# A change to a kernel

A Trainium2 kernel in Tile for eight cores. Each change is traced through the code before it is run; then its result is given, and at the end why.

## The inputs

From the reference program:

~~~python
D_MODEL = 1024
BATCH = 1
SEQ = 1024
DEPTH = 2
N_MIXERS = 2
N_LRU_LAYERS = (DEPTH + 1) // 2
N_SB_LAYERS = DEPTH // 2
LRU_HEADS = max(4, D_MODEL // 64)
LRU_BLOCK = max(16, (((4 * D_MODEL) // 3) // LRU_HEADS) // 16 * 16)
LRU_WIDTH = LRU_HEADS * LRU_BLOCK
LRU_C = 8.0
CONV_WIDTH = 4
SB_HEAD_DIM = 64
SB_HEADS = max(4, D_MODEL // SB_HEAD_DIM)
SB_WIDTH = SB_HEADS * SB_HEAD_DIM
Q_BLOCK = 128
RMS_EPS = 1e-6
kernel_name = "hybrid_rglru_stickbreaking_trunk"
_drawn_inputs = setup_float32
def setup_float32(seed: int = 0) -> dict:
    key = jax.random.key(0)
    ks = jax.random.split(key, 12)
    f32 = jnp.float32
    x = jax.random.normal(ks[0], (BATCH, SEQ, D_MODEL), f32)
    norm_g = 1.0 + 0.02 * jax.random.normal(ks[1], (DEPTH, D_MODEL), f32)
    final_norm_g = 1.0 + 0.02 * jax.random.normal(ks[2], (D_MODEL,), f32)
    lru_w_in = jax.random.normal(ks[3], (N_LRU_LAYERS, D_MODEL, 2 * LRU_WIDTH), f32) * D_MODEL ** -0.5
    lru_conv_w = jax.random.normal(ks[4], (N_LRU_LAYERS, CONV_WIDTH, LRU_WIDTH), f32) * CONV_WIDTH ** -0.5
    lru_conv_b = 0.01 * jax.random.normal(ks[5], (N_LRU_LAYERS, LRU_WIDTH), f32)
    lru_w_gates = jax.random.normal(ks[6], (N_LRU_LAYERS, LRU_HEADS, LRU_BLOCK, 2 * LRU_BLOCK), f32) * LRU_BLOCK ** -0.5
    lru_b_gates = 0.01 * jax.random.normal(ks[7], (N_LRU_LAYERS, LRU_HEADS, 2 * LRU_BLOCK), f32)
    u = jax.random.uniform(ks[8], (N_LRU_LAYERS, LRU_WIDTH), f32, minval=0.9, maxval=0.999)
    a0 = u ** (1.0 / LRU_C)
    lru_lambda = jnp.log(a0) - jnp.log1p(-a0)
    lru_w_out = jax.random.normal(ks[9], (N_LRU_LAYERS, LRU_WIDTH, D_MODEL), f32) * LRU_WIDTH ** -0.5
    sb_w_in = jax.random.normal(ks[10], (N_SB_LAYERS, D_MODEL, 4 * SB_WIDTH), f32) * D_MODEL ** -0.5
    sb_w_out = jax.random.normal(ks[11], (N_SB_LAYERS, SB_WIDTH, D_MODEL), f32) * SB_WIDTH ** -0.5
    return {"x": x, "norm_g": norm_g, "final_norm_g": final_norm_g,
            "lru_w_in": lru_w_in, "lru_conv_w": lru_conv_w, "lru_conv_b": lru_conv_b,
            "lru_w_gates": lru_w_gates, "lru_b_gates": lru_b_gates, "lru_lambda": lru_lambda,
            "lru_w_out": lru_w_out, "sb_w_in": sb_w_in, "sb_w_out": sb_w_out}
def setup_float32(seed=0):
    import zlib
    import numpy as np
    out = dict(_drawn_inputs(seed))
    spreads = {}
    factors = {'norm_g': 3.594, 'final_norm_g': 2.784, 'lru_b_gates': 8.0}
    for name, (base, spread) in spreads.items():
        noise = np.random.default_rng([zlib.crc32(name.encode()), seed]).standard_normal(out[name].shape)
        drawn = base * np.exp(spread * noise) if base else spread * noise
        out[name] = __import__('jax').numpy.asarray(drawn.astype(out[name].dtype))
    for name, factor in factors.items():
        out[name] = (out[name] * factor).astype(out[name].dtype)
    return out
def setup_inputs():
    return {k: jnp.asarray(v).astype(jnp.bfloat16) for k, v in setup_float32(0).items()}
~~~

## The kernel

This version passes the check below.

~~~python
from concourse import mybir
import concourse.bass as bass
BF = mybir.dt.bfloat16
F32 = mybir.dt.float32
AF = mybir.ActivationFunctionType
OP = mybir.AluOpType
GROUPS = [list(range(8))]
ALL = ("core_a", "core_b", "hbm")
EPS = 1e-6
BIG = 30000.0
def input_shard_spec():
    return {
        "lru_conv_w": (None, None, ALL),
        "lru_conv_b": (None, ALL),
        "lru_w_gates": (None, ALL, None, None),
        "lru_b_gates": (None, ALL, None),
        "lru_lambda": (None, ALL),
    }
def kernel(tc, ins, outs):
    nc = tc.nc
    V, S, G, T, SY = nc.vector, nc.scalar, nc.gpsimd, nc.tensor, nc.sync
    out = outs[0][0]
    x = ins["x"][0]
    from contextlib import ExitStack
    es = ExitStack()
    with es:
        wp = es.enter_context(tc.sbuf_pool(name="wp", bufs=1))
        wo1 = wp.tile([128, 10, 1024], BF, name="wo1")
        wo2 = wp.tile([128, 8, 1024], BF, name="wo2")
        sbw = wp.tile([128, 8, 512], BF, name="sbw")
        sbr = sbw
        h2T = wp.tile([128, 8, 8, 128], BF, name="h2T")
        xown = wp.tile([128, 1024], BF, name="xown")
        x2 = wp.tile([128, 1024], F32, name="x2")
        fg = wp.tile([128, 1024], BF, name="fg")
        ident = wp.tile([128, 128], BF, name="ident")
        identf = wp.tile([128, 128], F32, name="identf")
        negtri = wp.tile([128, 128], BF, name="negtri")
        selw = wp.tile([128, 255], BF, name="selw")
        ygr = wp.tile([128, 2, 5, 128], BF, name="ygr")
        ogr = wp.tile([128, 8, 128], BF, name="ogr")
        kA = wp.tile([128, 2, 1024], BF, name="kA")
        qA = wp.tile([128, 2, 1024], BF, name="qA")
        mhalf = wp.tile([128, 8], F32, name="mhalf")
        stat2 = wp.tile([128, 8], F32, name="stat2")
        prm = wp.tile([128, 28], F32, name="prm")
        prmb = wp.tile([128, 28], BF, name="prmb")
        lru = ExitStack()
        lp = lru.enter_context(tc.sbuf_pool(name="lp", bufs=1))
        pst = lru.enter_context(tc.psum_pool(name="pst", bufs=2))
        psm = lru.enter_context(tc.psum_pool(name="psm", bufs=6))
        xs = [lp.tile([128, 1024], BF, name=f"x{i}") for i in range(8)]
        xT = [lp.tile([128, 8, 512], BF, name=f"xT{i}") for i in range(2)]
        wir = [lp.tile([128, 8, 160], BF, name=f"wir{i}") for i in range(2)]
        rstdB = [lp.tile([128, 512], F32, name=f"rstdB{i}") for i in range(2)]
        xbs = [lp.tile([80, 1040], BF, name=f"xbs{i}") for i in range(2)]
        xc = [lp.tile([96, 1024], BF, name=f"xc{i}") for i in range(2)]
        wg = lp.tile([96, 2, 160], BF, name="wg")
        praw = [lp.tile([n, 128], BF, name=f"praw{i}") for i, n in enumerate((8, 12, 8))]
        L = lp.tile([80, 2], F32, name="L")
        m4L = lp.tile([80, 2], F32, name="m4L")
        p2L = lp.tile([80, 2], F32, name="p2L")
        diag = lp.tile([80, 8, 80], BF, name="diag")
        ssq = [lp.tile([128, 4], F32, name=f"ssq{i}") for i in range(2)]
        rs = [lp.tile([128, 4], F32, name=f"rs{i}") for i in range(2)]
        yg = [lp.tile([80, 8, 128], BF, name=f"yg{i}") for i in range(2)]
        junk = lp.tile([128, 512], BF, name="junk")
        sqj = lp.tile([128, 1024], BF, name="sqj")
        def quad(name, dt):
            return [[lp.tile([80, 512], dt, name=f"{name}{h}{f}") for f in range(2)] for h in range(2)]
        thr, thi, av = quad("thr", F32), quad("thi", BF), quad("av", F32)
        Wv = thr
        gs, thg, sg, p1, qq = quad("gs", BF), quad("thg", BF), quad("sg", BF), quad("p1", BF), quad("qq", BF)
        hh = quad("hh", BF)
        def warm(n):
            pw = psm.tile([128, 512], F32, name="pw", tag="m")
            for _ in range(n):
                T.matmul(pw[:], lhsT=junk[:, 0:128], rhs=junk[:], start=True, stop=True)
        ms = ExitStack()
        ms.enter_context(tc.manual_schedule())
        V.memset(ident[:], 1.0)
        V.memset(praw[1][:], 0.0)
        V.memset(junk[:], 0.0)
        for i in range(8):
            SY.dma_start(out=xs[i][:], in_=x[128 * i:128 * i + 128, :])
        pid = G.partition_id()
        S.dma_start(out=praw[0][:], in_=ins["norm_g"][0].rearrange("(k p) -> k p", p=128))
        S.dma_start(out=praw[1][0:8, 0:80], in_=ins["lru_conv_w"][0].rearrange("k (h p) -> (k h) p", p=80))
        S.dma_start(out=praw[1][8:10, 0:80], in_=ins["lru_conv_b"][0].rearrange("(h p) -> h p", p=80))
        S.dma_start(out=praw[1][10:12, 0:80], in_=ins["lru_lambda"][0].rearrange("(h p) -> h p", p=80))
        G.affine_select(out=ident[:], in_=ident[:], pattern=[[1, 128]], base=0, channel_multiplier=-1,
                        compare_op=OP.is_equal, fill=0.0)
        def load_wi(p):
            G.dma_start(out=wir[p][:], in_=ins["lru_w_in"][0][:, bass.ds(pid * 160 + 1280 * p, 160)].rearrange("(k p) c -> p k c", p=128))
        load_wi(0)
        SY.dma_start(out=praw[2][:], in_=ins["norm_g"][1].rearrange("(k p) -> k p", p=128))
        SY.dma_start(out=wg[0:80], in_=ins["lru_w_gates"][0].rearrange("h i o -> i h o"))
        SY.dma_start(out=wg[80:81], in_=ins["lru_b_gates"][0].unsqueeze(0))
        for R in range(8):
            SY.dma_start(out=wo1[16 * R:16 * R + 16],
                         in_=ins["lru_w_out"][0][R * 160:R * 160 + 160].rearrange("(b a) d -> a b d", a=16))
        G.memset(mhalf[:], -0.5)
        G.memset(xc[0][64:96], 1.0)
        G.memset(xc[1][64:96], 1.0)
        load_wi(1)
        G.dma_start(out=xown[:], in_=x[bass.ds(pid * 128, 128), :])
        for w in range(4):
            G.dma_start(out=sbr[:, :, 128 * w:128 * w + 128],
                        in_=ins["sb_w_in"][0][:, bass.ds(pid * 128 + 1024 * w, 128)].rearrange("(k p) c -> p k c", p=128))
        SY.dma_start(out=wo2[:], in_=ins["sb_w_out"][0].rearrange("(k p) d -> p k d", p=128))
        SY.dma_start(out=fg[:], in_=ins["final_norm_g"][:].unsqueeze(0).to_broadcast([128, 1024]))
        V.tensor_copy(identf[:], ident[:])
        V.memset(xbs[0][:, 0:3], 0.0)
        V.memset(xbs[1][:, 0:3], 0.0)
        V.memset(qA[:], 0.0)
        V.memset(selw[:], 0.0)
        V.memset(selw[:, 127:128], 1.0)
        V.memset(negtri[:], -1.0)
        warm(5)
        def rsqrt(dst, src, n):
            V.tensor_scalar(out=src, in0=src, scalar1=1.0 / 1024.0, scalar2=EPS, op0=OP.mult, op1=OP.add)
            G.tensor_tensor(out=dst, in0=src, in1=mhalf[:, 0:n], op=OP.pow)
        def SQ(i):
            S.activation(sqj[:], xs[i][:], AF.Square, accum_out=ssq[i // 4][:, i % 4:i % 4 + 1])
        def TR(i):
            pt = pst.tile([128, 8, 128], BF, name="pt")
            for k in range(8):
                T.transpose(pt[:, k], xs[i][:, 128 * k:128 * k + 128], ident[:])
            V.tensor_copy(xT[i // 4][:, :, 128 * (i % 4):128 * (i % 4) + 128], pt[:])
        def BC(hf):
            pb = psm.tile([128, 512], F32, name="pb", tag="m")
            for i in range(4):
                T.matmul(pb[:, 128 * i:128 * i + 128], lhsT=rs[hf][:, i:i + 1].to_broadcast([128, 128]),
                         rhs=identf[:], start=True, stop=True)
            V.tensor_copy(rstdB[hf][:], pb[:])
        def inproj(p, h, hf):
            ps = psm.tile([80, 512], F32, name="ps", tag="m")
            for k in range(8):
                T.matmul(ps[:], lhsT=wir[p][:, k, 80 * h:80 * h + 80], rhs=xT[hf][:, k], start=(k == 0), stop=(k == 7))
            return ps
        def XBE(ps, h, f):
            V.tensor_tensor(out=xbs[h][:, 3 + 512 * f:3 + 512 * f + 512], in0=ps[:], in1=rstdB[f][0:80], op=OP.mult)
        def CONV(h, f):
            pc = psm.tile([80, 512], F32, name="pc", tag="m")
            for k in range(4):
                T.matmul(pc[:], lhsT=diag[:, 2 * k + h], rhs=xbs[h][:, 512 * f + k:512 * f + k + 512], start=(k == 0), stop=(k == 3))
            V.tensor_scalar(out=xc[h][0:80, 512 * f:512 * f + 512], in0=pc[:], scalar1=prm[0:80, 16 + h:17 + h], scalar2=None, op0=OP.add)
        def GATES(h, f):
            t = slice(512 * f, 512 * f + 512)
            pr = psm.tile([80, 512], F32, name="pr", tag="m")
            T.matmul(pr[:], lhsT=wg[0:81, h, 0:80], rhs=xc[h][0:81, t], start=True, stop=True)
            pi = psm.tile([80, 512], F32, name="pi", tag="m")
            T.matmul(pi[:], lhsT=wg[0:81, h, 80:160], rhs=xc[h][0:81, t], start=True, stop=True)
            S.activation(thr[h][f][:], pr[:], AF.Tanh, scale=0.5)
            S.activation(thi[h][f][:], pi[:], AF.Tanh, scale=0.5)
            S.activation(av[h][f][:], thr[h][f][:], AF.Exp, scale=m4L[:, h:h + 1], bias=m4L[:, h:h + 1])
            S.activation(Wv[h][f][:], thr[h][f][:], AF.Tanh, scale=p2L[:, h:h + 1], bias=p2L[:, h:h + 1])
            G.tensor_scalar(out=thi[h][f][:], in0=thi[h][f][:], scalar1=1.0, scalar2=1.0, op0=OP.mult, op1=OP.add)
            G.tensor_tensor(out=p1[h][f][:], in0=thi[h][f][:], in1=xc[h][0:80, t], op=OP.mult)
        def SQRT(h, f):
            S.activation(Wv[h][f][:], Wv[h][f][:], AF.Sqrt, scale=1.0 / 16.0)
        def SCAN(h, f):
            V.scalar_tensor_tensor(out=qq[h][f][:], in0=av[h][f][:], scalar=1.0, in1=Wv[h][f][:], op0=OP.add, op1=OP.mult)
            V.tensor_tensor(out=qq[h][f][:], in0=p1[h][f][:], in1=qq[h][f][:], op=OP.mult)
            V.tensor_tensor_scan(out=hh[h][f][:], data0=av[h][f][:], data1=qq[h][f][:],
                                 initial=(0.0 if f == 0 else hh[h][0][:, 511:512]), op0=OP.mult, op1=OP.add)
        def GATE(h, f):
            pg = inproj(1, h, f)
            V.tensor_tensor(out=gs[h][f][:], in0=pg[:], in1=rstdB[f][0:80], op=OP.mult)
            S.activation(thg[h][f][:], gs[h][f][:], AF.Tanh, scale=0.5)
        def SG(h, f, eng):
            if eng is G:
                G.tensor_scalar(out=thg[h][f][:], in0=thg[h][f][:], scalar1=1.0, scalar2=1.0, op0=OP.mult, op1=OP.add)
                G.tensor_tensor(out=sg[h][f][:], in0=thg[h][f][:], in1=gs[h][f][:], op=OP.mult)
            else:
                V.scalar_tensor_tensor(out=sg[h][f][:], in0=thg[h][f][:], scalar=1.0, in1=gs[h][f][:], op0=OP.add, op1=OP.mult)
        def YG(h, f):
            V.tensor_tensor(out=yg[h][:].rearrange("p s t -> p (s t)")[:, 512 * f:512 * f + 512], in0=hh[h][f][:], in1=sg[h][f][:], op=OP.mult)
        def fold(p):
            V.tensor_tensor(out=wir[p][:], in0=wir[p][:], in1=prmb[:, 0:8].unsqueeze(2).to_broadcast([128, 8, 160]), op=OP.mult)
        def small(i, n, lo):
            pp = pst.tile([128, n], BF, name="pp", tag="pt")
            T.transpose(pp[:], praw[i][:], ident[0:n, 0:n])
            V.tensor_copy(prm[:, lo:lo + n], pp[:])
            V.tensor_copy(prmb[:, lo:lo + n], pp[:])
        for i in range(4):
            SQ(i)
            TR(i)
            if i == 1:
                small(0, 8, 0)
        rsqrt(rs[0][:], ssq[0][:], 4)
        fold(0)
        x00 = inproj(0, 0, 0)
        small(1, 12, 8)
        V.tensor_tensor(out=diag[:], in0=ident[0:80, 0:80].unsqueeze(1).to_broadcast([80, 8, 80]),
                        in1=prmb[0:80, 8:16].unsqueeze(2).to_broadcast([80, 8, 80]), op=OP.mult)
        S.activation(L[:], prm[0:80, 18:20], AF.Softplus, scale=-1.0)
        BC(0)
        XBE(x00, 0, 0)
        for i in range(4, 8):
            SQ(i)
            TR(i)
            if i == 5:
                CONV(0, 0)
        V.tensor_scalar(out=m4L[:], in0=L[:], scalar1=-4.0, scalar2=None, op0=OP.mult)
        V.tensor_scalar(out=p2L[:], in0=L[:], scalar1=2.0, scalar2=None, op0=OP.mult)
        rsqrt(rs[1][:], ssq[1][:], 4)
        GATES(0, 0)
        x01 = inproj(0, 0, 1)
        BC(1)
        XBE(x01, 0, 1)
        x10 = inproj(0, 1, 0)
        CONV(0, 1)
        XBE(x10, 1, 0)
        GATES(0, 1)
        fold(1)
        x11 = inproj(0, 1, 1)
        CONV(1, 0)
        XBE(x11, 1, 1)
        SQRT(0, 0)
        SQRT(0, 1)
        GATES(1, 0)
        SCAN(0, 0)
        CONV(1, 1)
        GATES(1, 1)
        SCAN(0, 1)
        SQRT(1, 0)
        SQRT(1, 1)
        GATE(0, 0)
        SG(0, 0, G)
        GATE(0, 1)
        SG(0, 1, V)
        SCAN(1, 0)
        YG(0, 0)
        YG(0, 1)
        GATE(1, 0)
        with tc.collective(replica_groups=GROUPS, shared_outs=[ygr[:]], sems=2) as cc:
            n0 = cc.remote_dma_broadcast_einops(ygr[:, 0], yg[0][:], remote_sem=cc.sems[0],
                                                rearrange="R (b a) S t -> S (R a) b t", sizes={"a": 16})
            SG(1, 0, G)
            GATE(1, 1)
            SCAN(1, 1)
            YG(1, 0)
            SG(1, 1, V)
            YG(1, 1)
            cc.wait_inc(cc.sems[0], n0, acquire=[ygr[:, 0]])
            n1 = cc.remote_dma_broadcast_einops(ygr[:, 1], yg[1][:], remote_sem=cc.sems[1],
                                                rearrange="R (b a) S t -> S (R a) b t", sizes={"a": 16})
            cc.wait_inc(cc.sems[1], n1, acquire=[ygr[:, 1]])
        small(2, 8, 20)
        for k in range(8):
            V.tensor_scalar(out=sbw[:, k], in0=sbr[:, k], scalar1=prm[:, 20 + k:21 + k], scalar2=None, op0=OP.mult)
        G.affine_select(out=negtri[:], in_=negtri[:], pattern=[[-1, 128]], base=0, channel_multiplier=1,
                        compare_op=OP.is_gt, fill=0.0)
        for h in range(2):
            rows = slice(64, 128) if h == 0 else slice(0, 64)
            V.memset(kA[rows, h], -1.0)
            G.affine_select(out=kA[rows, h].rearrange("p (j s) -> p j s", s=128),
                            in_=kA[rows, h].rearrange("p (j s) -> p j s", s=128),
                            pattern=[[-1, 8], [0, 128]], base=0, channel_multiplier=1,
                            compare_op=OP.is_gt, fill=0.0)
        ms.close()
        lru.close()
        ap = es.enter_context(tc.sbuf_pool(name="ap", bufs=1))
        ar = es.enter_context(tc.sbuf_pool(name="ar", bufs=3))
        pm = es.enter_context(tc.psum_pool(name="pm", bufs=2))
        h2 = ap.tile([128, 1024], BF, name="h2")
        h2o = ap.tile([128, 8, 128], BF, name="h2o")
        sq2 = ap.tile([128, 1024], BF, name="sq2")
        vp = ap.tile([128, 8, 4, 64], BF, name="vp")
        sgt = ap.tile([128, 1024], BF, name="sgt")
        gt = ap.tile([128, 1024], BF, name="gt")
        tg = ap.tile([128, 1024], BF, name="tg")
        og = ap.tile([128, 8, 128], BF, name="og")
        G.memset(vp[:], 0.0)
        for n in range(2):
            po = pm.tile([128, 512], F32, name="po", tag="mm")
            for j in range(10):
                T.matmul(po[:], lhsT=ygr[:, j // 5, j % 5], rhs=wo1[:, j, 512 * n:512 * n + 512], start=(j == 0), stop=(j == 9))
            V.tensor_tensor(out=x2[:, 512 * n:512 * n + 512], in0=po[:], in1=xown[:, 512 * n:512 * n + 512], op=OP.add)
            S.activation(sq2[:, 512 * n:512 * n + 512], x2[:, 512 * n:512 * n + 512], AF.Square, accum_out=stat2[:, n:n + 1])
        V.tensor_tensor(out=stat2[:, 2:3], in0=stat2[:, 0:1], in1=stat2[:, 1:2], op=OP.add)
        rsqrt(stat2[:, 3:4], stat2[:, 2:3], 1)
        V.tensor_scalar(out=h2[:], in0=x2[:], scalar1=stat2[:, 3:4], scalar2=None, op0=OP.mult)
        pt2 = pm.tile([128, 8, 128], BF, name="pt2", tag="mm")
        for k in range(8):
            T.transpose(pt2[:, k], h2[:, 128 * k:128 * k + 128], ident[:])
        V.tensor_copy(h2o[:], pt2[:])
        with tc.collective(replica_groups=GROUPS, shared_outs=[h2T[:]], sems=1) as cc:
            n = cc.remote_dma_broadcast_einops(h2T[:], h2o[:], remote_sem=cc.sems[0], repeat="R p k t -> S p R k t")
            cc.wait_inc(cc.sems[0], n, acquire=[h2T[:]])
        def proj(w, c):
            ps = pm.tile([128, 512], F32, name="pq", tag="mm")
            for k in range(8):
                T.matmul(ps[:], lhsT=sbw[:, k, 128 * w:128 * w + 128], rhs=h2T[:, 4 * c:4 * c + 4, k, :], start=(k == 0), stop=(k == 7))
            return ps
        blocks = {}
        def geom(c, j):
            lo = max(128 * j, 512 * c)
            return lo, 512 * (c + 1) - lo
        for c in range(2):
            t = slice(512 * c, 512 * c + 512)
            pq = proj(0, c)
            for h in range(2):
                r = slice(64 * h, 64 * h + 64)
                V.tensor_scalar(out=qA[r, h, t], in0=pq[r], scalar1=0.125, scalar2=None, op0=OP.mult)
            pk = proj(1, c)
            for h in range(2):
                r = slice(64 * h, 64 * h + 64)
                V.tensor_copy(kA[r, h, t], pk[r])
            for j in range(4 * c + 4):
                lo, w = geom(c, j)
                z = pm.tile([128, 2, 512], F32, name="z", tag="z")
                for h in range(2):
                    T.matmul(z[:, h, 0:w], lhsT=kA[:, h, 128 * j:128 * j + 128], rhs=qA[:, h, lo:lo + w], start=True, stop=True)
                spf = ap.tile([128, 2, w], F32, name=f"spf{c}_{j}")
                sp = ap.tile([128, 2, w], BF, name=f"sp{c}_{j}")
                S.activation(spf[:], z[:, :, 0:w], AF.Softplus)
                if 128 * j >= 512 * c:
                    G.affine_select(out=sp[:, :, 0:128], in_=spf[:, :, 0:128], pattern=[[0, 2], [1, 128]], base=0,
                                    channel_multiplier=-1, compare_op=OP.is_gt, fill=0.0)
                    G.affine_select(out=spf[:, :, 0:128], in_=spf[:, :, 0:128], pattern=[[0, 2], [1, 128]], base=0,
                                    channel_multiplier=-1, compare_op=OP.is_gt, fill=BIG)
                    if w > 128:
                        G.tensor_copy(sp[:, :, 128:w], spf[:, :, 128:w])
                else:
                    G.tensor_copy(sp[:], spf[:])
                blocks[c, j] = (spf, sp)
        for c in range(2):
            t = slice(512 * c, 512 * c + 512)
            pg = proj(3, c)
            V.tensor_copy(gt[:, t], pg[:])
            for R in range(4 * c, 4 * c + 4):
                pv = pm.tile([128, 512], F32, name="pv", tag="mm")
                for k in range(8):
                    T.matmul(pv[:, 0:128], lhsT=h2T[:, R, k, :], rhs=sbw[:, k, 256:384], start=(k == 0), stop=(k == 7))
                V.tensor_copy(vp[:, R, 0:4:3, :], pv[:, 0:128].rearrange("p (h d) -> p h d", h=2))
        S.activation(tg[:], gt[:], AF.Tanh, scale=0.5)
        V.scalar_tensor_tensor(out=sgt[:], in0=tg[:], scalar=1.0, in1=gt[:], op0=OP.add, op1=OP.mult)
        for c in range(2):
            nj = 4 * c + 4
            for h in range(2):
                pr = pm.tile([128, 512], F32, name="pr", tag="rr")
                for j in range(nj):
                    lo, w = geom(c, j)
                    row = j + (64 if h == 0 else 0)
                    T.matmul(pr[:, 512 - w:512], lhsT=selw[:, 127 - row:255 - row], rhs=blocks[c, j][1][:, h], start=(j == 0), stop=(j == nj - 1))
                rows = slice(64, 128) if h == 0 else slice(0, 64)
                V.tensor_copy(qA[rows, h, 512 * c:512 * c + 512], pr[rows])
        for c in range(2):
            nj = 4 * c + 4
            po = pm.tile([128, 512], F32, name="pav", tag="rr")
            for j in range(nj):
                lo, w = geom(c, j)
                spf, sp = blocks[c, j]
                z = pm.tile([128, 2, 512], F32, name="z2", tag="z")
                for h in range(2):
                    T.matmul(z[:, h, 0:w], lhsT=kA[:, h, 128 * j:128 * j + 128], rhs=qA[:, h, lo:lo + w], start=True, stop=False)
                    T.matmul(z[:, h, 0:w], lhsT=negtri[:], rhs=sp[:, h], start=False, stop=True)
                V.tensor_tensor(out=spf[:], in0=z[:, :, 0:w], in1=spf[:], op=OP.subtract)
                att = ar.tile([128, 2, 512], BF, name="att")
                S.activation(att[:, :, 0:w], spf[:], AF.Exp)
                for h in range(2):
                    T.matmul(po[:, 512 - w:512], lhsT=vp[:, j, 2 * h:2 * h + 2, :].rearrange("p a d -> p (a d)"), rhs=att[:, h, 0:w],
                             start=(j == 0 and h == 0), stop=(j == nj - 1 and h == 1))
            V.scalar_tensor_tensor(out=og[:].rearrange("p s t -> p (s t)")[:, 512 * c:512 * c + 512], in0=po[:], scalar=0.5,
                                   in1=sgt[:, 512 * c:512 * c + 512], op0=OP.mult, op1=OP.mult)
        with tc.collective(replica_groups=GROUPS, shared_outs=[ogr[:]], sems=1) as cc:
            n = cc.remote_dma_broadcast_einops(ogr[:], og[:], remote_sem=cc.sems[0], rearrange="R p S t -> S p R t")
            cc.wait_inc(cc.sems[0], n, acquire=[ogr[:]])
        x3 = ap.tile([128, 1024], F32, name="x3")
        ob = ap.tile([128, 1024], BF, name="ob")
        oall = ap.tile([128, 8, 1024], BF, name="oall")
        for n in range(2):
            po = pm.tile([128, 512], F32, name="po2", tag="mm")
            for j in range(8):
                T.matmul(po[:], lhsT=ogr[:, j], rhs=wo2[:, j, 512 * n:512 * n + 512], start=(j == 0), stop=(j == 7))
            V.tensor_tensor(out=x3[:, 512 * n:512 * n + 512], in0=po[:], in1=x2[:, 512 * n:512 * n + 512], op=OP.add)
            S.activation(sq2[:, 512 * n:512 * n + 512], x3[:, 512 * n:512 * n + 512], AF.Square, accum_out=stat2[:, 4 + n:5 + n])
        V.tensor_tensor(out=stat2[:, 6:7], in0=stat2[:, 4:5], in1=stat2[:, 5:6], op=OP.add)
        rsqrt(stat2[:, 7:8], stat2[:, 6:7], 1)
        V.scalar_tensor_tensor(out=ob[:], in0=x3[:], scalar=stat2[:, 7:8], in1=fg[:], op0=OP.mult, op1=OP.mult)
        with tc.collective(replica_groups=GROUPS, shared_outs=[oall[:]], sems=1) as cc:
            n = cc.remote_dma_broadcast_einops(oall[:], ob[:], remote_sem=cc.sems[0], repeat="R p d -> S p R d")
            cc.wait_inc(cc.sems[0], n, acquire=[oall[:]])
        SY.dma_start(out=out[:, :].rearrange("(r p) d -> p r d", p=128), in_=oall[:])
~~~

## The check

Each version is built for the chip and then run in the instruction-level simulator with its race detector on. The run must end, and the outputs must be finite and agree with the reference within bounds. A version can fail by a data race, a semaphore race, a deadlock, NaN or inf, wrong values, a read of memory that it has not written, or a refusal by the build. The simulator fills memory that was never written with NaN and refuses most reads of bytes that still belong to an earlier tile. Tile gives a tile its slot at its first write; tiles of one tag take their slots in the order in which the code first writes them, while other ready work may be reordered; a deadlock over slots is found when the kernel is built.

## Change 1, to the kernel above

~~~diff
--- before.py
+++ after.py
@@ -66,6 +66,7 @@
         yg = [lp.tile([80, 8, 128], BF, name=f"yg{i}") for i in range(2)]
         junk = lp.tile([128, 512], BF, name="junk")
         sqj = lp.tile([128, 1024], BF, name="sqj")
+        sqv = lp.tile([128, 1024], BF, name="sqv")
         def quad(name, dt):
             return [[lp.tile([80, 512], dt, name=f"{name}{h}{f}") for f in range(2)] for h in range(2)]
         thr, thi, av = quad("thr", F32), quad("thi", BF), quad("av", F32)
@@ -121,7 +122,11 @@
             V.tensor_scalar(out=src, in0=src, scalar1=1.0 / 1024.0, scalar2=EPS, op0=OP.mult, op1=OP.add)
             G.tensor_tensor(out=dst, in0=src, in1=mhalf[:, 0:n], op=OP.pow)
         def SQ(i):
-            S.activation(sqj[:], xs[i][:], AF.Square, accum_out=ssq[i // 4][:, i % 4:i % 4 + 1])
+            if i % 2 == 0:
+                S.activation(sqj[:], xs[i][:], AF.Square, accum_out=ssq[i // 4][:, i % 4:i % 4 + 1])
+            else:
+                V.scalar_tensor_tensor(out=sqv[:], in0=xs[i][:], scalar=1.0, in1=xs[i][:], op0=OP.mult, op1=OP.mult,
+                                       accum_out=ssq[i // 4][:, i % 4:i % 4 + 1])
         def TR(i):
             pt = pst.tile([128, 8, 128], BF, name="pt")
             for k in range(8):
@@ -177,35 +182,42 @@
         def YG(h, f):
             V.tensor_tensor(out=yg[h][:].rearrange("p s t -> p (s t)")[:, 512 * f:512 * f + 512], in0=hh[h][f][:], in1=sg[h][f][:], op=OP.mult)
         def fold(p):
-            V.tensor_tensor(out=wir[p][:], in0=wir[p][:], in1=prmb[:, 0:8].unsqueeze(2).to_broadcast([128, 8, 160]), op=OP.mult)
+            for k in range(8):
+                V.tensor_scalar(out=wir[p][:, k], in0=wir[p][:, k], scalar1=prm[:, k:k + 1], scalar2=None, op0=OP.mult)
         def small(i, n, lo):
             pp = pst.tile([128, n], BF, name="pp", tag="pt")
             T.transpose(pp[:], praw[i][:], ident[0:n, 0:n])
             V.tensor_copy(prm[:, lo:lo + n], pp[:])
             V.tensor_copy(prmb[:, lo:lo + n], pp[:])
         for i in range(4):
+            TR(i)
+            warm(1)
             SQ(i)
-            TR(i)
             if i == 1:
                 small(0, 8, 0)
-        rsqrt(rs[0][:], ssq[0][:], 4)
-        fold(0)
-        x00 = inproj(0, 0, 0)
         small(1, 12, 8)
         V.tensor_tensor(out=diag[:], in0=ident[0:80, 0:80].unsqueeze(1).to_broadcast([80, 8, 80]),
                         in1=prmb[0:80, 8:16].unsqueeze(2).to_broadcast([80, 8, 80]), op=OP.mult)
         S.activation(L[:], prm[0:80, 18:20], AF.Softplus, scale=-1.0)
+        rsqrt(rs[0][:], ssq[0][:], 4)
+        warm(2)
+        fold(0)
+        TR(4)
+        SQ(4)
+        x00 = inproj(0, 0, 0)
         BC(0)
         XBE(x00, 0, 0)
-        for i in range(4, 8):
-            SQ(i)
-            TR(i)
-            if i == 5:
-                CONV(0, 0)
+        TR(5)
         V.tensor_scalar(out=m4L[:], in0=L[:], scalar1=-4.0, scalar2=None, op0=OP.mult)
         V.tensor_scalar(out=p2L[:], in0=L[:], scalar1=2.0, scalar2=None, op0=OP.mult)
+        CONV(0, 0)
+        SQ(5)
+        TR(6)
+        SQ(6)
+        GATES(0, 0)
+        TR(7)
+        SQ(7)
         rsqrt(rs[1][:], ssq[1][:], 4)
-        GATES(0, 0)
         x01 = inproj(0, 0, 1)
         BC(1)
         XBE(x01, 0, 1)
~~~

### Trace

1. The diff, hunk by hunk.
   - Hunk 1: a new `lp` tile `sqv`, [128, 1024] bf16, 2048 bytes per partition.
   - Hunk 2: `SQ(i)` for odd i moves from `S.activation` to `V.scalar_tensor_tensor`, writing `sqv` and one column of `ssq[i // 4]`.
   - Hunk 3a: `fold(p)` becomes eight `V.tensor_scalar` calls using `prm[:, k:k + 1]` (fp32) in place of one `tensor_tensor` with `prmb[:, 0:8]`.
   - Hunk 3b: first loop is now `TR(i)`, `warm(1)`, `SQ(i)`; four more `pw` tiles of tag "m" in `psm`.
   - Hunk 3c: `small(1, 12, 8)`, `diag` and the Softplus move ahead of `rsqrt(rs[0]...)`; `warm(2)` is added; `TR(4)`, `SQ(4)` precede `x00`.
   - Hunk 3d: the second loop is unrolled, with `CONV(0, 0)` after `TR(5)` and `GATES(0, 0)` before `TR(7)`.

2. Space in SBUF. `wp`: 20480 + 16384 + 8192 + 16384 + 2048 + 4096 + 2048 for wo1 to fg, 1536 for ident, identf, negtri and selw, 2560 + 2048 + 4096 + 4096 for ygr, ogr, kA and qA, and 232 small: 84200 bytes. `lp`, with the new tile: xs 16384, xT 16384, wir 5120, rstdB 4096, xbs 4160, xc 4096, wg 640, praw 768, diag 1280, yg 4096, junk 1024, sqj and sqv 4096, quads 45056, small 88: 107288. Together 191488 bytes, about 187 KiB. The Trainium skill's SBUF page gives about 208 KiB usable, so some 20 KiB remain before alignment. The later pools open after `lru.close()` and do not meet `sqv`.

3. Is the new `SQ` legal? `in0=xs[i][:]` and `in1=xs[i][:]` are both bf16 SBUF from partition 0, so the two inputs share a start quadrant; the hang clause of the Trainium skill's VectorE page needs different quadrants. The main output is bf16 SBUF, the accumulator output fp32 [128, 1], so the sum is not kept in a narrow type. The scalar is an immediate.

4. Does the accumulator give a sum of squares? The element is (x · 1.0) · x. `S.activation(..., accum_out=...)` adds along the free dimension. For `scalar_tensor_tensor` with an accumulator, the Trainium skill does not say which operation reduces; if it were `op1` (mult), the column would hold a product of 1024 squares and the row scales would be wrong. Nothing printed decides it. This stays an open risk, not a finding.

5. Who writes `ssq` before it is read? `ssq[0]`: columns 0 and 2 from ScalarE (i = 0, 2), 1 and 3 from VectorE (i = 1, 3). `ssq[1]`: `SQ(4)` and `SQ(6)` on ScalarE, `SQ(5)` and `SQ(7)` on VectorE. `rsqrt(rs[0]...)` is written after all of the first four, and `rsqrt(rs[1]...)` after `SQ(7)`. All eight columns exist before the in-place `V.tensor_scalar(out=src, in0=src...)`. The read after a VectorE accumulator on the same engine needs a semaphore wait; Tile tracks the tile access and emits it.

6. `sqv` is written four times by VectorE and never read. Its reuse is a write after a write on VectorE, which Tile tracks and orders like the read in step 5; no other engine touches it.

7. `fold(p)`. For k = 0: `wir[p][:, 0]` is [128, 160] bf16, scaled by `prm[:, 0:1]`; k = 7 uses `prm[:, 7:8]`. `small(0, 8, 0)` writes `prm[:, 0:8]` at i == 1 of the first loop, before `fold(0)`. The values are those of `prmb[:, 0:8]`, since both copies come from the bf16 `pp`. Does the in-place form misbehave in a two-port mode? The VectorE page's measured failure is a partial overlap with shifted addresses; here input and output coincide. k over 8 with 160 columns covers all of `wir[p]`. `inproj(0, 0, 0)` follows `fold(0)`, and `fold(1)` stays before `GATE`.

8. PSUM tag "m", six slots. First writes in order: `warm(5)`, four `warm(1)`, `warm(2)`, x00, pb, pc, pr, pi, x01, pb, and so on. Each `pw` is written by TensorE only and has no reader, so it is released after its last matmul. `pw` reads `junk`, set by `V.memset(junk[:], 0.0)`. From x00 on, x01 is the sixth tile, so pb(0), pc, pr, pi and x01 may sit beside x00 without a reuse; the seventh, BC(1)'s pb, needs one of these slots back, and pb(0)'s and x00's are free after `BC(0)`'s copy and `XBE(x00, 0, 0)`, written long before. `pst` has two slots and "m" six, one 2 KiB bank each: eight banks.

9. Tag "pt", two slots: pt0, pt1, pp(0), pt2, pt3, pp(1), pt4, pt5, pt6, pt7, and last pp(2) from `small(2, 8, 20)`. Every tile is drained by the `V.tensor_copy` written directly after its transposes. Could VectorE be stuck ahead of such a copy? Before the copy of pt2, VectorE runs `SQ(1)`, which needs only the load of `xs[1]`, and `small(0)`'s copies, which need the TensorE transpose just before. Before pt4's copy stand `small(1)`'s copies, `diag`, rsqrt's first op and `fold(0)`: they wait for DMAs, transposes and ScalarE's `SQ(0)`, `SQ(2)`, none of which waits for pt4. No cycle.

10. ScalarE's order: SQ(0), SQ(2), Softplus, SQ(4), SQ(6), then GATES(0, 0)'s activations. Softplus waits for `prm[0:80, 18:20]`, written by `small(1)` (columns 8 to 19). `m4L` and `p2L` are written on VectorE before `CONV(0, 0)`, hence before `GATES(0, 0)` uses them as scale and bias.

11. `CONV(0, 0)` reads `xbs[0]` columns k to k + 511, at most 514. `XBE(x00, 0, 0)` writes 3 to 514 and a memset writes 0 to 2. `diag` and `prm[0:80, 16:17]` come from `small(1)`. Complete.

12. `BC(0)` reads `rs[0]` from the GpSimd pow and `identf`; both are written earlier. `XBE` then reads `rstdB[0]` and x00. `x00` reads `xT[0]`, filled by TR(0) to TR(3). `TR(4)` in front writes `xT[1]`, another tile.

13. `GATES(0, 0)` before `TR(7)`: its GpSimd operations on `thi` and `p1` now precede the GpSimd pow for `rs[1]`. Could that close a cycle? They wait for ScalarE's Tanh, which waits for pi and SQ(6); pi waits for `xc[0]` from CONV. None waits for `rs[1]`, whose first reader `BC(1)` comes after x01. `xc[0]` row 80 is set to 1.0 by the GpSimd memset of rows 64 to 95, and CONV's write to rows 0 to 79 follows that memset in code order. x01 needs `xT[1]` in full, and TR(4) to TR(7) all precede it.

14. Weighing: order, slots, sources and space all close. The riskiest new access is the VectorE accumulator into `ssq`; its order closes at `rsqrt(rs[1][:], ssq[1][:], 4)`, which follows `SQ(7)`, and its reduction is the only unproved point (wrong values if it were not a sum). The forecast is a pass.

Verdict before the run: it passes the check (chance of passing: 86 in 100).

### Result

The version passed the check.

## Why change 1 passed

A near version read memory that it had not written, or went out of bounds:

~~~text
concourse.bass_interp.WorkerFailure: Worker process crashed during simulation: 1 (exit code 1), 2 (exit code 1), 3 (exit code 1), 4 (exit code 1), 5 (exit code 1), 6 (exit code 1), 7 (exit code 1), 8 (exit code 1)
Worker 1 raised RuntimeError: Attempt to read data for sbuf tensor m4L_148 (id: 48) accessed memory that's uninitialized
(The other workers' errors are in this exception's `raised`, and on stderr.)
~~~

From that version to this one:

~~~diff
--- before.py
+++ after.py
@@ -209,4 +209,6 @@
         XBE(x00, 0, 0)
         TR(5)
+        V.tensor_scalar(out=m4L[:], in0=L[:], scalar1=-4.0, scalar2=None, op0=OP.mult)
+        V.tensor_scalar(out=p2L[:], in0=L[:], scalar1=2.0, scalar2=None, op0=OP.mult)
         CONV(0, 0)
         SQ(5)
@@ -216,6 +218,4 @@
         TR(7)
         SQ(7)
-        V.tensor_scalar(out=m4L[:], in0=L[:], scalar1=-4.0, scalar2=None, op0=OP.mult)
-        V.tensor_scalar(out=p2L[:], in0=L[:], scalar1=2.0, scalar2=None, op0=OP.mult)
         rsqrt(rs[1][:], ssq[1][:], 4)
         x01 = inproj(0, 0, 1)
~~~

The easiest place to break was the early `GATES(0, 0)`. Its Exp and Tanh activations take `scale=m4L[:, h:h + 1], bias=m4L[:, h:h + 1]` and the `p2L` counterparts. The change moves that call in front of `TR(7)`.

What keeps it right is that `V.tensor_scalar(out=m4L[:], in0=L[:], scalar1=-4.0, ...)` and the `p2L` line stand before `CONV(0, 0)`, and so before `GATES(0, 0)`. Their source `L` comes from the Softplus, written earlier still. Outside a loop, as here, Tile itself records a read's dependency on a write only if the write has been traced before the read.

The near version put those two lines after `SQ(7)`, so they came behind the call that reads them. Its message is "Attempt to read data for sbuf tensor m4L_148 (id: 48) accessed memory that's uninitialized". The two runs differ only in the place of these lines. The message names the tensor but not the instruction; the reader is the Exp of `GATES(0, 0)`, the only use of `m4L` that the near version writes above the line that fills it.

The rule that a read of unwritten memory fails comes from the check's text and the message. On a chip such a read would take whatever bytes SBUF held as scale and bias; not run.

The trace in hindsight. The forecast was right. Step 10 decided it: it places the `m4L` and `p2L` writes before `CONV(0, 0)`, "hence before `GATES(0, 0)` uses them as scale and bias", which is the order the near version breaks.

One number is false, without effect on the forecast: step 2 counts 1536 bytes for ident, identf, negtri and selw, but they take 256 + 512 + 256 + 510 = 1534. The space sum is therefore 84198 + 107288 = 191486 bytes before alignment, which still fits. The six tag "m" tiles from x00 to x01 recount as stated.

Step 4 left open how the accumulator of `scalar_tensor_tensor` reduces. The pass settles it in the simulator: a product in place of a sum would have spoilt the row scales. No run on a chip is given. Step 14 ranked this accumulator as the riskiest access, while the near version failed on the order that step 10 closed.

To carry over. When a reordering moves a helper call earlier in hand-ordered code, list every small operand the helper reads, per-partition scale and bias included, and check that each one's write still stands above the call.
